# A change to a kernel

A Trainium2 kernel in Tile. Each change is traced through the code before it is run; then its result is given, and at the end why.

## The inputs

From the reference program:

~~~python
D_MODEL = 1024
BATCH = 1
SEQ = 1024
DEPTH = 2
RET_HEADS = 4
RET_DK = 128
RET_DV = 128
RET_CHUNK = 128
ROPE_BASE = 10000.0
GDN_HEADS = 4
GDN_DK = 128
GDN_DV = 128
GDN_CHUNK = 64
SHORT_CONV = 4
RET_WIDTH = RET_HEADS * RET_DV
GDN_WIDTH = GDN_HEADS * GDN_DV
MIX0_OUT = RET_WIDTH + GDN_WIDTH
MIX0_SPLITS = (RET_HEADS * RET_DK, RET_HEADS * RET_DK, RET_WIDTH, RET_WIDTH,
               GDN_HEADS * GDN_DK, GDN_HEADS * GDN_DK, GDN_WIDTH, GDN_WIDTH,
               GDN_HEADS, GDN_HEADS)
MIX0_IN = sum(MIX0_SPLITS)
D_RNN = D_MODEL
LRU_BLOCKS = 8
LRU_BLOCK = D_RNN // LRU_BLOCKS
LRU_CONV = 4
LRU_C = 8.0
D_FF = ((8 * D_MODEL // 3 + 127) // 128) * 128
FFN_CONV = 3
EPS = 1e-6
N_EVEN = (DEPTH + 1) // 2
N_ODD = DEPTH // 2
kernel_name = "hybrid_retention_gdn_rglru_convffn"
~~~

The reference program's inputs, by name, type and shape:

~~~text
x: float32 [1, 1024, 1024]
norm_mix: float32 [2, 1024]
norm_ffn: float32 [2, 1024]
ret_gdn_w_in: float32 [1, 1024, 4104]
gdn_conv_w: float32 [1, 4, 1536]
gdn_a_log: float32 [1, 4]
gdn_dt_bias: float32 [1, 4]
gdn_out_gain: float32 [1, 128]
ret_gdn_w_out: float32 [1, 1024, 1024]
lru_w_in: float32 [1, 1024, 2048]
lru_conv_w: float32 [1, 4, 1024]
lru_conv_b: float32 [1, 1024]
lru_w_a: float32 [1, 8, 128, 128]
lru_b_a: float32 [1, 1024]
lru_w_x: float32 [1, 8, 128, 128]
lru_b_x: float32 [1, 1024]
lru_lambda: float32 [1, 1024]
lru_w_out: float32 [1, 1024, 1024]
ffn_w_up: float32 [2, 1024, 5632]
ffn_conv_w: float32 [2, 3, 5632]
ffn_conv_b: float32 [2, 5632]
ffn_w_down: float32 [2, 2816, 1024]
norm_final: float32 [1024]
~~~

## The kernel

This version passes the check below. Parts that the changes do not touch are left out, as marked.

~~~python
import math
from contextlib import ExitStack
from functools import partial
import numpy as np
import concourse.bacc as _bacc
import concourse.bass as bass
import concourse.tile as tile
from concourse import mybir
from concourse._compat import with_exitstack
from concourse.bass_utils import run_bass_kernel_spmd
F32 = mybir.dt.float32
F32R = mybir.dt.float32r
AF = mybir.ActivationFunctionType
ALU = mybir.AluOpType
AX = mybir.AxisListType
P = 128
T = 1024
D = 1024
KT = D // P
HALF = 512
NCH = T // P
NH = 4
DFF = 2816
NPAIR = DFF // P
EPS = 1e-6
RING = 6
NEG = -1.0e30
COLS = {}
def _col_layout():
    off = 0
    for name, n in (
        ("g_mix0", 8), ("g_mix1", 8), ("g_ffn0", 8), ("g_ffn1", 8), ("g_fin", 8),
        ("gdn_conv", 4 * 12), ("out_gain", 1), ("a_log", 4), ("dt_bias", 4),
        ("lru_conv", 4 * 8), ("lru_cb", 8), ("lru_ba", 8), ("lru_bx", 8), ("lru_lam", 8),
        ("ffn_conv0", 3 * 44), ("ffn_cb0", 44), ("ffn_conv1", 3 * 44), ("ffn_cb1", 44),
    ):
        COLS[name] = (off, n)
        off += n
    return off
NCOLS = _col_layout()
SQ = ["ident", "m_strict", "m_attn", "tri", "tri_c", "rev", "half", "ones"]
def _constants():
    idx = np.arange(P)
    i, j = idx[:, None], idx[None, :]
    sq = {
        "ident": (i == j),
        "m_strict": np.where(i > j, 0.0, NEG),
# ... lines 48 to 53 left out
    }
    squares = np.concatenate([np.asarray(sq[n], np.float32) for n in SQ], axis=1)
    lg = np.log1p(-np.exp2(-5.0 - np.arange(NH)))
    sc = 128.0 ** -0.5
    dmask = np.concatenate(
        [np.where(j >= i, np.exp(lg[h] * np.maximum(j - i, 0)), 0.0) * sc for h in range(NH)], axis=1)
    qdec = np.concatenate(
        [np.broadcast_to(np.exp(lg[h] * (idx + 1.0)) * sc, (P, P)) for h in range(NH)], axis=1)
    ktail = np.stack([np.exp(lg[h] * (P - 1 - idx)) for h in range(NH)], axis=1)
    ret = np.concatenate([dmask, qdec, ktail], axis=1).astype(np.float32)
    half = 64
# ... lines 65 to 70 left out
RET_CD = [float(np.exp(np.log1p(-np.exp2(-5.0 - h)) * P)) for h in range(NH)]
def f32(ap):
    return ap.bitcast(F32)
def bc_mid(ap, n):
    return ap.unsqueeze(1).to_broadcast([ap.shape[0], n, ap.shape[1]])
def bc_last(ap, n):
    return ap.unsqueeze(2).to_broadcast([ap.shape[0], ap.shape[1], n])
class Block:
    def __init__(self, ctx, tc, I, out, stop=None):
        self.ctx, self.tc, self.nc, self.I, self.out = ctx, tc, tc.nc, I, out
        nc = tc.nc
        pool = lambda n, b, **k: ctx.enter_context(tc.tile_pool(name=n, bufs=b, **k))
        self.perm = pool("perm", 1)
        self.wraw_p = pool("wraw", 7)
        self.kept = pool("kept", 6)
        self.wsp = pool("wsp", RING)
        self.tp = pool("tp", 3)
        self.sm = pool("sm", 2)
        self.psum = pool("psum", 4, space=bass.MemoryType.PSUM)
        self.cols = self.perm.tile([P, NCOLS], F32, name="cols")
        nc.sync.dma_start(self.cols, I["cols"])
        self.ident = self.perm.tile([P, P], F32, name="ident")
        self.ones = self.perm.tile([P, 1], F32, name="ones")
        nc.gpsimd.memset(self.ones, 1.0)
        self.npow = self.perm.tile([P, 32], F32, name="npow")
        nc.gpsimd.memset(self.npow, -0.5)
        self.H = [self.perm.tile([P, T], F32, name=f"h{m}") for m in range(KT)]
        self.s1 = self.perm.tile([P, 2, 32, 256], F32R, name="s1")
        self.s1_flat = self.s1.rearrange("p a b c -> p (a b c)")
        self.R = self.perm.tile([P, T], F32, name="R")
        self.halo = [self.perm.tile([P, T + 4], F32, name=f"halo{k}") for k in range(2)]
        for b in self.halo:
            nc.gpsimd.memset(b[:, 0:4], 0.0)
        self.nhalo = 0
        self.npp = 0
        self.lo_engine = nc.gpsimd
        self.has_row = [False, False]
        self.clock, self.timed, self.lanes = 0, [], {}
        self.order, self.loaded, self.qpos = self.quarter_order(), [], 0
        self.loading = self.load_all()
    def open_s2(self, stack):
        self.s2 = stack.enter_context(self.tc.tile_pool(name="s2", bufs=1)).tile([P, 2, 24, 256], F32R, name="s2")
        self.s2_flat = self.s2.rearrange("p a b c -> p (a b c)")
    def slots1(self, i, n=1):
        return self.s1_flat[:, i * HALF:(i + n) * HALF]
    def slots2(self, i, n=1):
        return self.s2_flat[:, i * HALF:(i + n) * HALF]
    def col(self, name, i):
        off, n = COLS[name]
        assert i < n
        return self.cols[:, off + i:off + i + 1]
    def cols_of(self, name):
        off, n = COLS[name]
        return self.cols[:, off:off + n]
    def pp(self, both=False):
        self.npp += 1
        tag = "pc" if both and self.npp % 2 else "pp"
        return self.psum.tile([P, HALF], F32, tag=tag, name="ps")
    def pc(self):
        return self.psum.tile([P, HALF], F32, tag="pc", name="pc")
    def t(self):
        return self.tp.tile([P, T], F32, tag="t", name="t")
    def next_halo(self):
        self.nhalo += 1
        return self.halo[self.nhalo % 2]
    def quarter_order(self):
        o = [(("mix_in", i), 2) for i in (20, 21, 22)] + [(("mix_ab",), 2)]
# ... lines 138 to 140 left out
        o += [(("mix_in", i), 2) for i in (28, 29, 30, 31)]
        out = lambda name, n: [((name + "ab"[u], m), 1) for ms in self.groups(n) for u in range(2) for m in ms]
        o += out("mix_out", 0) + out("mix_out", 1)
        for layer in range(2):
            if layer == 1:
                for i in range(8):
                    o.append((("lru_in", 8 + i), 2))
                    if i >= 1:
                        o.append((("lru_g", i - 1), 1))
                    if i >= 2:
                        o.append((("lru_in", i - 2), 2))
                o += [(("lru_g", 7), 1), (("lru_in", 6), 2), (("lru_in", 7), 2)]
                o += out("lru_out", 0) + out("lru_out", 1)
            o += [((f"ffn_up{layer}", p), 7) for p in range(NPAIR)]
            o += [((f"ffn_w{layer}", c, t), 7) for c in range(2) for t in range(4)]
            o += [x for _ in range(2 + layer) for x in out(f"ffn_d{layer}", 1)]
        return [(key, j) for key, n in o for j in range(n)]
    @staticmethod
    def groups(n):
        return [(0, 1, 2, 3), (4,), (5,), (6,), (7,)] if n == 0 else [(m,) for m in range(KT)]
    def quarter(self, key, j=0, hold=None):
        assert self.order[self.qpos] == (key, j), (self.order[self.qpos], key, j)
        self.qpos += 1
        self.prefetch(self.qpos - 1 if hold is None else hold)
        return self.loaded[self.qpos - 1]
    def prefetch(self, hold):
        while len(self.loaded) < min(hold + RING, len(self.order)):
            self.loaded.append(next(self.loading))
    def unit(self, *key):
        hold = self.qpos
        return [self.quarter(key, j, hold) for j in range(2)]
    def load_all(self):
        seen = len(self.loaded)
        while seen < len(self.order):
            key = self.order[seen][0]
            src = self.I[key[0]]
            if key[0].startswith("ffn_up"):
                for q in self.load_pair(src[key[1]], src[NPAIR + key[1]]):
                    seen += 1
                    yield q
                continue
            if key[0].startswith("ffn_w"):
                c, t = key[1:]
                for q in self.load_pair(src[c, 2 * t], src[c, 2 * t + 1]):
                    seen += 1
                    yield q
                continue
            if key[0] == "mix_ab":
                for i in range(2):
                    seen += 1
                    yield self.split_ab(src[:, i * 32:(i + 1) * 32])
                continue
            for i in key[1:]:
                src = src[i]
            for c in range(0, src.shape[1], HALF):
                w = min(HALF, src.shape[1])
                raw = self.raw()
                self.nc.sync.dma_start(raw[:, 0:w], src[:, c:c + w])
                seen += 1
                yield self.split_quarter(raw, self.lo_engine, w)
    def raw(self):
        return self.wraw_p.tile([P, HALF], F32, tag="raw", name="raw")
    def split_quarter(self, raw, eng, w=HALF):
        hi, lo = (self.wsp.tile([P, HALF], F32R, tag=t, name=t) for t in ("whi", "wlo"))
        self.nc.scalar.copy(hi[:, 0:w], raw[:, 0:w])
        eng.tensor_tensor(lo[:, 0:w], raw[:, 0:w], f32(hi[:, 0:w]), ALU.subtract)
        return hi, lo
    def split_ab(self, src):
        nc = self.nc
        raw = self.raw()[:, 0:32].rearrange("p (k c) -> p k c", k=4)
        nc.sync.dma_start(raw, src.rearrange("p (k c) -> p k c", k=4))
        w = self.wsp.tile([P, HALF], F32R, tag="whi", name="wab")
        w3 = w.rearrange("p (k c) -> p k c", k=4)
        nc.vector.memset(f32(w), 0.0)
        nc.scalar.copy(w3[:, :, 0:8], raw)
        nc.vector.tensor_tensor(w3[:, :, 8:16], raw, f32(w3[:, :, 0:8]), ALU.subtract)
        return w
    def load_pair(self, s1, s2):
        nc = self.nc
        V = nc.vector
        a11, a21, sum1, sum2, a22, a12 = (self.raw() for _ in range(6))
        for t, src, j in ((a11, s1, 0), (a21, s2, 0), (a22, s2, 1), (a12, s1, 1)):
            nc.sync.dma_start(t, src[:, j * HALF:(j + 1) * HALF])
        s = lambda raw: self.split_quarter(raw, V)
        yield s(a11)
        V.tensor_tensor(sum1, a21, a22, ALU.add)
# ... lines 227 to 234 left out
    def mm3(self, ps, whi, wlo, xhi, xlo, start, stop, more=False):
        mm = partial(self.nc.tensor.matmul, skip_group_check=more)
        mm(ps, whi, xhi, start=start, stop=False)
        mm(ps, whi, xlo, start=False, stop=False)
        mm(ps, wlo, xhi, start=False, stop=stop)
    def slot(self, n=1):
        for _ in range(n):
            self.clock += 1
            due = [f for t, f in self.timed if t <= self.clock]
            self.timed = [(t, f) for t, f in self.timed if t > self.clock]
            for f in due:
                f()
            for lane in self.lanes.values():
                if lane["q"] and self.clock % lane["every"] == lane["phase"]:
                    self.step(lane)
    def step(self, lane):
        try:
            next(lane["q"][0])
        except StopIteration:
            lane["q"].pop(0)
            if lane["q"]:
                self.step(lane)
    def after(self, slots, fn):
        self.timed.append((self.clock + slots, fn))
    def lane(self, name, every=1, phase=0):
        self.lanes[name] = {"q": [], "every": every, "phase": phase}
        return self.lanes[name]["q"]
    def flush(self):
        for lane in self.lanes.values():
            while lane["q"]:
                self.step(lane)
        while self.timed:
            due, self.timed = self.timed, []
            for _, f in due:
                f()
    def project(self, unit, evac):
        self.project_n([unit], [evac])
    def project_n(self, units, evacs):
        for n in range(2):
            sl = slice(n * HALF, (n + 1) * HALF)
            ps = [self.pp() for _ in units]
            for k in range(KT):
                c = slice(k % 4 * P, (k % 4 + 1) * P)
                xh, xl = self.X[k][n]
                for u, p in zip(units, ps):
                    hi, lo = u[k // 4]
                    self.mm3(p, hi[:, c], lo[:, c], xh, xl, k == 0, k == KT - 1)
                    self.slot()
            for evac, p in zip(evacs, ps):
# ... lines 284 to 287 left out
    def evac_r(self, dst, off=0):
        def f(n, sl, ps):
            assert self.has_row[n]
            self.nc.vector.tensor_tensor(dst[:, off + sl.start:off + sl.stop], ps, self.R[:, sl], ALU.mult)
        return f
    def norm_step(self, st, k, gain, n):
        nc = self.nc
        sl = slice(n * HALF, (n + 1) * HALF)
        src = self.H[k][:, sl]
        xh, xl = self.X[k][n]
        nc.scalar.activation(xh, src, AF.Copy, scale=self.col(gain, k))
        nc.vector.scalar_tensor_tensor(xl, src, self.col(gain, k), f32(xh), ALU.mult, ALU.subtract)
        self.square_step(st, k, src)
    def square_step(self, st, k, src, w=HALF, on_vector=KT):
        nc = self.nc
        if k in (0, on_vector):
            acc = (st["bufs"][0 if k == 0 else 3] if "bufs" in st else self.t())[:, 0:w]
            nc.scalar.activation(acc, src, AF.Square)
            st.setdefault("acc", []).append(acc)
            return
        if "bufs" in st:
            sq = st["bufs"][1 + k % 2][:, 0:w]
        else:
            if k % 2 or "sq" not in st:
                st["sq"] = self.t()
            sq = st["sq"][:, (k % 2) * HALF:(k % 2) * HALF + w]
        nc.scalar.activation(sq, src, AF.Square)
        eng = nc.vector if k > on_vector else nc.gpsimd
        eng.tensor_tensor(st["acc"][-1], st["acc"][-1], sq, ALU.add)
        if on_vector < k == KT - 2:
            a, b = st["acc"]
            nc.vector.tensor_tensor(b, a, b, ALU.add)
            st["acc"] = [b]
    def norm_tok(self, st, w=HALF):
        nc = self.nc
        n = w // P
        ps = self.pc()
        for c in range(n):
            for i, acc in enumerate(st["acc"]):
                nc.tensor.matmul(ps[:, c:c + 1], acc[:, c * P:(c + 1) * P], self.ones,
                                 start=i == 0, stop=i == len(st["acc"]) - 1)
            yield
        r = self.sm.tile([P, 4], F32, tag="rtok", name="rtok")
        nc.vector.tensor_scalar(r[:, 0:n], ps[:, 0:n], 1.0 / D, EPS, ALU.mult, ALU.add)
        nc.gpsimd.tensor_tensor(r[:, 0:n], r[:, 0:n], self.npow[:, 0:n], ALU.pow)
        st["r"] = r
    def norm_row(self, st, n=None, w=HALF):
        pr = st["row"] = self.pc()
        for c in range(w // P):
            self.nc.tensor.matmul(pr[:, c * P:(c + 1) * P], st["r"][:, c:c + 1].to_broadcast([P, P]), self.ident,
                                  start=True, stop=True)
            yield
        if n is not None:
            self.nc.scalar.copy(self.R[:, n * HALF:(n + 1) * HALF], pr)
    def norm_rest(self, st, n, gap):
        yield from self.norm_tok(st)
        yield from range(gap)
        yield from self.norm_row(st, n)
        self.has_row[n] = True
    @staticmethod
    def run(gen):
        for _ in gen:
            pass
    def steps(self, slots, gen, every=1):
        def go():
            try:
                next(gen)
            except StopIteration:
                return
            self.after(every, go)
        self.after(slots, go)
    def part(self, ys, name, groups, sl, each):
        w = sl.stop - sl.start
        n, c0 = divmod(sl.start, HALF)
        for ms in groups:
            ps = {m: self.pp(both=True)[:, 0:w] for m in ms}
            for u in range(2):
                for m in ms:
                    hi, lo = self.quarter((name + "ab"[u], m))
                    nk = min(4, len(ys) - 4 * u)
                    for kt in range(nk):
                        c = slice(kt * P, (kt + 1) * P)
                        yh, yl = (a[:, c0:c0 + w] for a in ys[4 * u + kt][n])
                        self.mm3(ps[m], hi[:, c], lo[:, c], yh, yl, u == 0 and kt == 0, u == 1 and kt == nk - 1)
                        self.slot()
                    if u == 1:
                        h = self.H[m][:, sl]
                        self.nc.vector.tensor_tensor(h, ps[m], h, ALU.add)
                        each(m, h)
    def down_norm(self, ys, name, gain, groups, then):
        self.has_row = [False, False]
        for n in range(2):
            st = {}
            self.part(ys, name, groups(n), slice(n * HALF, (n + 1) * HALF), lambda m, h: then(n, st, m, h))
    def down_x(self, ys, name, gain):
        def then(n, st, m, h):
            self.norm_step(st, m, gain, n)
            if m == KT - 1:
                self.steps((9, 7)[n], self.norm_rest(st, n, 3))
        self.down_norm(ys, name, gain, lambda n: self.groups(1), then)
    def down_pairs(self, ys, name, gain):
        self.build, self.built = {}, [0, 0]
        def then(n, st, m, h):
            st["bufs"] = [self.halo[n][:, 4 + HALF:]] + [b[:, 4:4 + HALF] for b in self.halo] + \
                [self.R[:, n * HALF:(n + 1) * HALF]]
            self.square_step(st, m, h, on_vector=5)
            if m == KT - 1:
                self.build[n] = self.pair_operands(st, n, gain, (4, 3)[n])
                self.steps((5, 8)[n], self.build[n])
        self.down_norm(ys, name, gain, self.groups, then)
    def place1(self, q):
        return [(self.slots1(16 * n + 2 * q), self.slots1(16 * n + 2 * q + 1)) for n in range(2)]
    def place2(self, q):
        return [(self.slots2(12 * n + 2 * q), self.slots2(12 * n + 2 * q + 1)) for n in range(2)]
    def split(self, src, places):
        for n in range(2):
            self.split_half(src[:, n * HALF:(n + 1) * HALF], places[n])
        return places
    def split_half(self, src, place, eng=None):
        hi, lo = place
        self.nc.scalar.copy(hi, src)
        (eng or self.nc.vector).tensor_tensor(lo, src, f32(hi), ALU.subtract)
    def load_split(self, src, places, eng=None):
        for n in range(2):
            raw = self.raw()
            self.nc.sync.dma_start(raw, src[:, n * HALF:(n + 1) * HALF])
            self.split_half(raw, places[n], eng if n else None)
        return places
    def pair_operands(self, st, n, gain, gap):
        nc = self.nc
        V, A = nc.vector, nc.scalar
        b11, b22, b12 = (self.t().rearrange("p (k c) -> p k c", k=4) for _ in range(3))
        def scaled(dst, i, j):
            for k in range(4):
                c = slice(n * HALF + j * 256, n * HALF + j * 256 + 256)
                A.activation(dst[:, k, :], self.H[4 * i + k][:, c], AF.Copy, scale=self.col(gain, 4 * i + k))
        def normal(dst, j):
            V.tensor_tensor(dst, dst, bc_mid(row[:, j * 256:j * 256 + 256], 4), ALU.mult)
        self.run(self.norm_tok(st))
        scaled(b11, 0, 0)
        scaled(b22, 1, 1)
        scaled(b12, 0, 1)
        yield from range(gap)
        self.run(self.norm_row(st))
        row = (self.R[:, 0:HALF], self.halo[1][:, 4 + HALF:4 + T])[n]
        A.copy(row, st["row"])
        def put(o, src):
            hi, lo = (self.operand(o)[:, n, e:e + 4, :] for e in (0, 4))
            A.copy(hi, src)
            V.tensor_tensor(lo, src, f32(hi), ALU.subtract)
            self.built[n] += 1
        sub = lambda out, a, b: V.tensor_tensor(out, a, b, ALU.subtract)
        w = lambda: range(3 - 2 * n)
        normal(b11, 0)
        normal(b12, 1)
        yield from w()
        put(0, b11)
        sub(b11, b12, b11)
        yield from w()
        put(1, b11)
        normal(b22, 1)
        yield from w()
        sub(b11, b22, b11)
        put(2, b11)
        yield from w()
        put(3, b22)
        sub(b12, b22, b12)
        yield from w()
        put(4, b12)
        b21 = b22
        scaled(b21, 1, 0)
        normal(b21, 0)
        yield from w()
        put(5, b21)
        yield from w()
        sub(b11, b21, b11)
        put(6, b11)
    def operand(self, o):
        t, o = (self.s2, o) if o < 3 else (self.s1, o - 3)
        return t[:, :, o * 8:o * 8 + 8, :]
    BANK = "ACACABA"
    def pair_products(self, layer, p, then=None):
        key = (f"ffn_up{layer}", p)
        sums, banks = self.pair_sums(), {}
        for o in range(7):
            sums(o, self.pair_product(banks, o, self.quarter(key, o)))
            if then:
                then(o)
    def pair_halves(self, layer, p):
        key = (f"ffn_up{layer}", p)
        first = self.qpos
        sums = [self.pair_sums(n) for n in range(2)]
        banks = [{}, {}]
        q = {}
        for n, o in [(0, o) for o in range(6)] + [(1, 0), (1, 1), (0, 6)] + [(1, o) for o in range(2, 7)]:
# ... lines 483 to 487 left out
            if n == 1:
                self.prefetch(first + 1 + o)
    def pair_product(self, banks, o, quarter, n=None):
        hi, lo = quarter
        bank = self.BANK[o]
# ... lines 493 to 503 left out
    def pair_sums(self, n=None):
        V, A = self.nc.vector, self.nc.scalar
# ... lines 506 to 508 left out
        kept = {}
        def sums(o, ps):
            if o < 3:
                kept[o] = self.kept.tile([P, HALF], F32, tag="kept", name="kept")[:, 0:w]
                A.copy(kept[o], ps)
            elif o == 6:
                A.copy(dst(1, 0), v(ps))
            else:
                i, j, k = {3: (0, 1, 2), 4: (1, 1, 1), 5: (0, 0, 0)}[o]
                V.tensor_tensor(dst(i, j), v(ps), v(kept[k]), ALU.add)
        return sums
    def pair_added(self, t):
        V = self.nc.vector
        h = lambda i, j: self.H[2 * t + i].rearrange("p (h n c) -> p h n c", h=2, n=2)[:, :, j, :]
        to = ((0, 0), (1, 1), (0, 1), (0, 1), (1, 1), (0, 0), (1, 0))
        def sums(o, ps):
            V.tensor_tensor(h(*to[o]), ps.rearrange("p (h c) -> p h c", c=256), h(*to[o]), ALU.add)
        return sums
    def ffn(self, layer, gain):
        nc, I = self.nc, self.I
        V, A = nc.vector, nc.scalar
        y_dram = self.tc.dram_tile([NPAIR, P, T], F32, name=f"yf_dram{layer}")
        s_dram = self.tc.dram_tile([2, 4, 4, P, HALF], F32, name=f"sf_dram{layer}")
        def conv(tile_i, buf):
            t = self.t()
            w = lambda j: self.col(f"ffn_conv{layer}", 3 * tile_i + j)
            A.activation(t, buf[:, 2:2 + T], AF.Identity, scale=w(0), bias=self.col(f"ffn_cb{layer}", tile_i))
            for j in (1, 2):
                V.scalar_tensor_tensor(t, buf[:, 2 + j:2 + j + T], w(j), t, ALU.mult, ALU.add)
            return t
        blocks = lambda ap: ap.rearrange("p (n j c) -> p n j c", n=2, j=2)
        halves = lambda ap: ap.rearrange("p (n c) -> p n c", n=2)
        place = {1: 0, 4: 1, 2: 2, 6: 3}
# ... lines 542 to 577 left out
        def gate(p):
            tg = conv(p, self.halo[0])
            A.activation(tg, tg, AF.Silu)
            return tg
        def hidden(p, tg):
            tv = conv(NPAIR + p, self.halo[1])
            V.tensor_tensor(tg, tg, tv, ALU.mult)
            nc.sync.dma_start(y_dram[p], tg)
            if p < 16:
                store_sums(p, tg)
        for p in range(NPAIR):
            tg = []
            def after(o):
                if p < NPAIR - 1:
                    if o == 5:
                        tg.append(gate(p))
                elif o:
                    for q in (0, 1) if o == 1 else (o,):
                        load_set(0, q)
            if p == 0:
                self.pair_halves(layer, p)
                after(5)
            else:
                self.pair_products(layer, p, after)
            if p < NPAIR - 1:
                hidden(p, tg[0])
        ys = {}
        for c in range(2):
            for t in range(4):
                sums, banks = self.pair_added(t), {}
                for o in range(7):
                    sums(o, self.pair_product(banks, o, self.quarter((f"ffn_w{layer}", c, t), o)))
                    if (c, t) == (1, 3) and o in (1, 2):
                        for p in range(16, 20) if o == 1 else (20, 21):
                            ys[p] = self.load_split(y_dram[p], self.place2(p - 16))
                    if (c, t) == (0, 3) and o:
                        for q in (0, 1) if o == 1 else (o,):
                            load_set(1, q)
                if (c, t) == (0, 0):
                    hidden(NPAIR - 1, gate(NPAIR - 1))
        last = [ys[p] for p in range(16, NPAIR)]
        if gain is None:
            self.final(last, f"ffn_d{layer}")
        else:
            self.down_x(last, f"ffn_d{layer}", gain)
    def final(self, ys, name):
        nc = self.nc
        V = nc.vector
        def scale(st, sl, k, pr, eng=V):
            h = self.H[k][:, sl]
            if eng is V:
                V.scalar_tensor_tensor(h, h, self.col("g_fin", k), pr, ALU.mult, ALU.mult)
            else:
                nc.scalar.activation(h, h, AF.Copy, scale=self.col("g_fin", k))
                eng.tensor_tensor(h, h, pr, ALU.mult)
            nc.sync.dma_start(self.out[k * P:(k + 1) * P, sl], h)
        def part(t0, w, left):
            sl = slice(t0, t0 + w)
            st = {}
            def each(m, h):
                self.square_step(st, m, h, w, on_vector=4 if t0 > 0 else KT)
                for f in left.get(m, ()):
                    f()
            self.part(ys, name, self.groups(1), sl, each)
            return st, sl
        run = self.run
        s0 = part(0, 512, {})
        R0 = self.R[:, 0:HALF]
        s1 = part(512, 256, {2: [lambda: run(self.norm_tok(s0[0]))], 6: [lambda: run(self.norm_row(s0[0], 0))]})
        late = {k: [lambda k=k: scale(*s0, k, R0, nc.gpsimd if k % 2 else V)] for k in range(KT)}
        late[2].append(lambda: run(self.norm_tok(s1[0], 256)))
        late[4].append(lambda: run(self.norm_row(s1[0], w=256)))
        pr = lambda st: st["row"][:, 0:256]
        for k in range(5, KT):
            late[k] += [lambda j=j: scale(*s1, j, pr(s1[0])) for j in range(3 * (k - 5), min(3 * (k - 4), KT))]
        s2 = part(768, 256, late)
        run(self.norm_tok(s2[0], 256))
        run(self.norm_row(s2[0], w=256))
        for k in range(KT):
            scale(*s2, k, pr(s2[0]))
        self.flush()
    def rglru(self, gain):
        nc, I = self.nc, self.I
        V, A = nc.vector, nc.scalar
        sm = lambda name: self.perm.tile([P, 8], F32, name=name)
        sp = sm("sp")
        nl = sm("nl")
        V.tensor_scalar(nl, self.cols_of("lru_lam"), -1.0, None, ALU.mult)
        self.softplus(sp, nl, sm, "l")
        sp2 = sm("sp2")
        V.tensor_scalar(sp2, sp, 2.0, None, ALU.mult)
        spm4 = sm("spm4")
        V.tensor_scalar(spm4, sp, -4.0, None, ALU.mult)
        ba, bx = sm("ba"), sm("bx")
        V.tensor_scalar(ba, self.cols_of("lru_ba"), 0.5, None, ALU.mult)
        V.tensor_scalar(bx, self.cols_of("lru_bx"), 0.5, None, ALU.mult)
        xr, st = {}, {}
        stack = ExitStack()
        pool = stack.enter_context(self.tc.tile_pool(name="lru", bufs=1))
        us = pool.tile([P, 8 * HALF], F32, name="us")
        xs = pool.tile([P, 4 * T], F32R, name="xs")
        nu = [0]
        def u():
            nu[0] = (nu[0] + 1) % 8
            return us[:, nu[0] * HALF:(nu[0] + 1) * HALF]
        xbuf = {}
        def proj_x(i):
            unit = self.unit("lru_in", 8 + i)
            xbuf[i] = self.next_halo()
            self.project(unit, self.evac_r(xbuf[i], 4))
        def stage_x(i):
            buf = xbuf.pop(i)
            x = self.t()
            w = lambda j: self.col("lru_conv", 4 * i + j)
            A.activation(x, buf[:, 1:1 + T], AF.Identity, scale=w(0), bias=self.col("lru_cb", i))
            for j in (1, 2, 3):
                V.scalar_tensor_tensor(x, buf[:, 1 + j:1 + j + T], w(j), x, ALU.mult, ALU.add)
            xh, xl = (xs[:, (2 * (i % 2) + j) * T:(2 * (i % 2) + j + 1) * T] for j in range(2))
            self.split_half(x, (xh, xl))
            xr[i] = x, xh, xl
        def stage_g(i):
            x, xh, xl = xr.pop(i)
            hi, lo = self.quarter(("lru_g", i))
            hs = self.t()
            th = {}
            for n in range(2):
                sl = slice(n * HALF, (n + 1) * HALF)
                for q, b in ((0, ba), (1, bx)):
                    t = u()
                    c = slice(q * P, (q + 1) * P)
                    ps = self.pc()
                    self.mm3(ps, hi[:, c], lo[:, c], xh[:, sl], xl[:, sl], True, True)
                    A.activation(t, ps, AF.Tanh, scale=0.5, bias=b[:, i:i + 1])
                    th[n, q] = t
# ... lines 712 to 716 left out
            for n in range(2):
                sl = slice(n * HALF, (n + 1) * HALF)
                sq, tx, a = th[n, 0], th[n, 1], th[n, 2]
                V.scalar_tensor_tensor(tx, tx, 1.0, x[:, sl], ALU.add, ALU.mult)
                A.activation(sq, sq, AF.Sqrt)
                V.scalar_tensor_tensor(sq, a, 1.0, sq, ALU.add, ALU.mult)
                V.scalar_tensor_tensor(tx, tx, 0.5, sq, ALU.mult, ALU.mult)
                V.tensor_tensor_scan(hs[:, sl], a, tx, 0.0 if n == 0 else hs[:, HALF - 1:HALF], ALU.mult, ALU.add)
            st[i] = hs
        def stage_y(i):
            hs = st.pop(i)
            unit = self.unit("lru_in", i)
            def evac(n, sl, ps):
                g = u() if i < 6 else self.halo[i % 2][:, 4 + sl.start:4 + sl.stop]
                V.tensor_tensor(g, ps, self.R[:, sl], ALU.mult)
                A.activation(g, g, AF.Gelu_apprx_tanh)
                V.tensor_tensor(hs[:, sl], g, hs[:, sl], ALU.mult)
            self.project(unit, evac)
            if i < 6:
                nc.sync.dma_start(self.y_dram[i], hs)
            return hs
# ... lines 738 to 748 left out
        stage_g(7)
        stack.close()
        self.open_s2(self.ctx)
        ys = [self.load_split(self.y_dram[i], self.place2(i)) for i in range(4)]
        hs = [stage_y(6), stage_y(7)]
        ys += [self.load_split(self.y_dram[4 + i], self.place1(i)) for i in range(2)]
        ys += [self.split(hs[i], self.place1(2 + i)) for i in range(2)]
        self.down_pairs(ys, "lru_out", gain)
    def softplus(self, out, x, small, tag):
        nc = self.nc
        V = nc.vector
# ... lines 760 to 774 left out
    def mix0(self, gain):
        tc = self.tc
        self.q_dram = tc.dram_tile([NCH, P, HALF], F32, name="q_dram")
        self.v_dram = tc.dram_tile([NCH, P, HALF], F32, name="v_dram")
        self.gc_dram = tc.dram_tile([NH, NCH, P], F32, name="gc_dram")
        self.l_dram = tc.dram_tile([P, 32, 32], F32, name="l_dram")
        self.t_dram = tc.dram_tile([2, P, 32, 32], F32, name="t_dram")
        self.y_dram = tc.dram_tile([8, P, T], F32, name="y_dram")
        self.g_dram = tc.dram_tile([NH, P, T], F32, name="g_dram")
        self.og = self.perm.tile([P, 1], F32, name="og")
        self.nc.vector.tensor_scalar(self.og, self.col("out_gain", 0), 0.5, None, ALU.mult)
        self.X = [[(self.slots1(4 * k + n), self.slots1(4 * k + 2 + n)) for n in range(2)] for k in range(KT)]
        with tc.tile_pool(name="l0", bufs=1) as pool:
            gd = self._mix0(pool.tile([P, 24 * HALF], F32, name="l0"))
        self.s2_stack = ExitStack()
        self.open_s2(self.s2_stack)
        self._mix0_out(gain, gd)
    def gate2(self, unit):
        g = self.t()
        self.project(unit, self.evac_r(g))
        th = self.t()
        self.nc.scalar.activation(th, g, AF.Tanh, scale=0.5)
        self.nc.vector.scalar_tensor_tensor(g, th, 1.0, g, ALU.add, ALU.mult)
        return g
    def _mix0(self, room):
        tc, nc, I = self.tc, self.nc, self.I
        V, A, G, PE = nc.vector, nc.scalar, nc.gpsimd, nc.tensor
        H = self.H
# ... lines 803 to 813 left out
        def tmp2(name, n=1):
            p = places[name]
            if isinstance(p, tuple):
                turn[name] = turn.get(name, 0) + 1
                p = p[turn[name] % 2]
            return slots(p, n)
        used = [0]
        def carve(n):
            used[0] += n
            assert used[0] <= 4 * HALF
            return room[:, used[0] - n:used[0]]
        csq = carve((len(SQ) - 1) * P)
        sq = {n: csq[:, i * P:(i + 1) * P] for i, n in enumerate(SQ[1:])}
        small = lambda name: carve(32)
        hn = lambda t: t.rearrange("p (h n) -> p h n", h=NH)
        col = lambda t, h, n: t[:, h * NCH + n:h * NCH + n + 1]
        beta, gcc, ngcc, egc, ekt, cen, cdec = (small(n) for n in ("beta", "gcc", "ngcc", "egc", "ekt", "cen", "cdec"))
        def gates():
# ... lines 832 to 874 left out
        def conv_unit(kind, h):
            return self.unit("mix_in", {"q": 16, "k": 20, "v": 24}[kind] + h)
        def conv_tail(kind, h, buf, dst):
            ti = {"q": 0, "k": 4, "v": 8}[kind] + h
            c = self.t()
            w = lambda j: self.col("gdn_conv", 4 * ti + j)
            A.activation(c, buf[:, 1:1 + T], AF.Copy, scale=w(0))
            for j in (1, 2, 3):
                V.scalar_tensor_tensor(c, buf[:, 1 + j:1 + j + T], w(j), c, ALU.mult, ALU.add)
            th = self.t() if dst is None else dst
            A.activation(th, c, AF.Tanh, scale=0.5)
            V.scalar_tensor_tensor(th, th, 1.0, c, ALU.add, ALU.mult)
            return th
        def conv_head(kind, h, dst):
            unit = conv_unit(kind, h)
            buf = self.next_halo()
            self.project(unit, self.evac_r(buf, 4))
            return conv_tail(kind, h, buf, dst)
        K, L = H[0:4], H[4:8]
# ... lines 894 to 924 left out
        def coefs(h):
            c = slice(h * NCH, (h + 1) * NCH)
            G.tensor_tensor(rk[:, c], ssk[:, c], self.npow[:, 0:NCH], ALU.pow)
            V.scalar_tensor_tensor(ck[:, c], sb[:, c], -1.0, egc[:, c], ALU.mult, ALU.mult)
            V.scalar_tensor_tensor(cv[:, c], rk[:, c], 0.5, beta[:, c], ALU.mult, ALU.mult)
        def subst_load():
            lb = tmp2("lb", 2).rearrange("p (i j) -> p i j", i=32)
            nc.sync.dma_start(lb, self.l_dram)
            tb = tmp2("tb", 2).rearrange("p (i j) -> p i j", i=32)
            V.memset(tb, 0.0)
            V.memset(tmp2("tb", 2)[:, 0:1024:33], 1.0)
            tt = tmp2("tt", 2).rearrange("p (i j) -> p i j", i=32)
            return lb, tb, tt
        def subst_step(lb, tb, tt, j):
            m = 31 - j
            t = tt.rearrange("p i j -> p (i j)")[:, 0:m * (j + 1)].rearrange("p (i c) -> p i c", i=m)
            V.tensor_tensor(t, lb[:, j + 1:32, j:j + 1].to_broadcast([P, m, j + 1]),
                            tb[:, j:j + 1, 0:j + 1].to_broadcast([P, m, j + 1]), ALU.mult)
            V.tensor_tensor(tb[:, j + 1:32, 0:j + 1], tb[:, j + 1:32, 0:j + 1], t, ALU.subtract)
        def subst_store(lb, tb, tt):
            nc.sync.dma_start(self.t_dram[0], tb)
            V.tensor_copy(tt, tb.rearrange("p i j -> p j i"))
            nc.sync.dma_start(self.t_dram[1], tt)
# ... lines 948 to 1003 left out
        def qnorm(h, s):
            p = self.pc()
            for n in range(NCH):
                PE.matmul(p[:, n:n + 1], s[:, n * P:(n + 1) * P], self.ones, start=True, stop=True)
            V.tensor_scalar(irho[:, h * NCH:(h + 1) * NCH], p[:, 0:NCH], 4.0 * EPS, 128.0 * EPS, ALU.add, ALU.mult)
        def normalise(o, eps, ydst, i):
            s = tmp2(f"osq{i}")
            A.activation(s, o, AF.Square)
            v = self.sm.tile([P, 4], F32, tag="ov", name="ov", bufs=4)
# ... lines 1013 to 1020 left out
            def post():
                p = self.pc()
                for h in range(4):
                    PE.transpose(p[:, hs(h)], on[:, hs(h)], self.ident)
                A.copy(s, p)
                nc.sync.dma_start(ydst, ps4(s) if len(ydst.shape) == 3 else s)
# ... lines 1027 to 1089 left out
        def rot_head(ti):
            unit = self.unit("mix_in", ti)
            r = self.t()
            def evac(n, sl, ps):
                V.tensor_tensor(r[:, sl], ps, cosr[:, sl], ALU.mult)
                t = tmp2("rt")
                V.tensor_tensor(t[0:64, :], ps[64:128, :], sinr[0:64, sl], ALU.mult)
                V.tensor_tensor(t[64:128, :], ps[0:64, :], sinr[64:128, sl], ALU.mult)
                G.tensor_tensor(r[:, sl], r[:, sl], t, ALU.add)
            self.project(unit, evac)
            return r
        def ret_half(h, i, q, k, v):
# ... lines 1102 to 1115 left out
            vt = tmp2("rvt")
            A.copy(vt, p)
            yield
            p = self.pc()
# ... lines 1120 to 1135 left out
                PE.matmul(o[:, hs(c)], sc[:, hs(c)], vt[:, hs(c)], start=n == 0, stop=True)
                if n == 0:
                    V.tensor_copy(s1, kv[:, hs(c)])
                elif n < NCH - 1:
                    V.scalar_tensor_tensor(s1, s0, RET_CD[h], kv[:, hs(c)], ALU.mult, ALU.add)
            normalise(o, None, self.y_dram[h][:, sl], 1)
        gdn = self.lane("gdn", 2, 0)
        warm, ps = self.t(), self.pc()
        G.memset(warm[:, 0:P], 0.0)
        for _ in range(24):
            PE.matmul(ps[:, 0:P], warm[:, 0:P], warm[:, 0:P], start=True, stop=True)
        halo3 = slots(4, 3)[:, 0:T + 4]
        G.memset(halo3[:, 0:4], 0.0)
        bufs = self.halo + [halo3]
        raws = [[self.raw() if h < 2 else self.R[:, i * HALF:(i + 1) * HALF] for i in range(2)] for h in range(3)]
        units = [[tuple(self.wsp.tile([P, HALF], F32R, tag=t, name=t) for t in ("whi", "wlo")) for _ in range(2)]
                 for _ in range(3)]
        self.loaded, self.qpos = [q for u in units for q in u], 6
        def load_w(i):
            for h in range(3):
                raw, (hi, lo) = raws[h][i], units[h][i]
                nc.sync.dma_start(raw, I["mix_in"][20 + h][:, i * HALF:(i + 1) * HALF])
                A.copy(hi, raw)
                V.tensor_tensor(lo, raw, f32(hi), ALU.subtract)
        for n in range(2):
            sl = slice(n * HALF, (n + 1) * HALF)
            st = {}
            for k in range(KT):
                if n == 0 and k in (0, 4):
                    load_w(k // 4)
                nc.sync.dma_start(H[k][:, sl], I["xT"][k * P:(k + 1) * P, sl])
                self.norm_step(st, k, "g_mix0", n)
            if n == 0:
                nc.sync.dma_start(self.ident, I["squares"][:, 0:P])
                nc.sync.dma_start(csq, I["squares"][:, P:])
            self.steps(12 + 24 * n, self.norm_rest(st, n, 2))
        self.project_n(units, [self.evac_r(b, 4) for b in bufs])
        self.prefetch(6)
        for h in range(3):
            conv_tail("k", h, bufs[h], H[h])
        gdn += [gates()]
        self.step(self.lanes["gdn"])
        for h in range(3):
# ... lines 1179 to 1181 left out
        def subst():
            yield from range(3)
            sub = subst_load()
            yield from range(2)
            for j in range(31):
                subst_step(*sub, j)
                yield
            subst_store(*sub)
            yield from range(8)
# ... lines 1191 to 1209 left out
        S = [tmp2("S0"), tmp2("S1")]
# ... lines 1211 to 1213 left out
        nc.scalar.dma_start(retc, I["retc"])
        cosr, sinr = (b[:, 4:4 + T] for b in self.halo)
        nc.scalar.dma_start(cosr, I["rope"][:, 0:T])
        nc.scalar.dma_start(sinr, I["rope"][:, T:2 * T])
# ... lines 1218 to 1228 left out
            self.project(unit, self.evac_r(v))
            ret += [ret_half(h, i, q, k, v) for i in range(2)]
        gd = self.gate2(self.unit("mix_in", 28))
        self.flush()
        self.lanes = {}
        return gd
    def _mix0_out(self, gain, gd):
        nc, I = self.nc, self.I
        V = nc.vector
        order = (4, 5, 6, 0, 7, 1, 2, 3)
        places = [self.place2(i) for i in range(4)] + [self.place1(i) for i in range(4)]
        for k in range(KT):
            nc.sync.dma_start(self.H[k], I["xT"][k * P:(k + 1) * P, :])
        ys = {}
        def gate(y):
            if y < 4:
                g = self.t()
                nc.sync.dma_start(g, self.g_dram[y])
            else:
                g = gd if y == 4 else self.gate2(self.unit("mix_in", 24 + y))
            s = self.t()
            nc.sync.dma_start(s, self.y_dram[y])
            V.scalar_tensor_tensor(g, g, 0.5 if y < 4 else self.og, s, ALU.mult, ALU.mult)
            ys[y] = self.split(g, places[order.index(y)])
        for y in order:
            gate(y)
        self.down_pairs([ys[y] for y in order], "mix_out", gain)
def _units_up(w):
    n = w.shape[1] // P
    return np.ascontiguousarray(w.reshape(KT, P, n, P).transpose(2, 1, 0, 3)).reshape(n, P, KT * P)
def _units_down(name, w):
    n = w.shape[0] // P
    x = w.reshape(n, P, KT, P).transpose(2, 1, 0, 3)
    return {name + q: np.ascontiguousarray(y).reshape(KT, P, -1) for q, y in (("a", x[:, :, :4]), ("b", x[:, :, 4:]))}
def _cols(a):
    a = np.asarray(a)
    return a.reshape(-1, P).T
def _taps(w):
    w = np.asarray(w)
    return w.reshape(w.shape[0], -1, P).transpose(2, 1, 0).reshape(P, -1)
def _inputs(a):
    squares, ret, rope = _constants()
    bcast = lambda v: np.broadcast_to(np.asarray(v).reshape(1, -1), (P, v.size))
    cols = {
        "g_mix0": _cols(a["norm_mix"][0]), "g_mix1": _cols(a["norm_mix"][1]),
        "g_ffn0": _cols(a["norm_ffn"][0]), "g_ffn1": _cols(a["norm_ffn"][1]),
        "g_fin": _cols(a["norm_final"]),
        "gdn_conv": _taps(a["gdn_conv_w"][0]), "out_gain": _cols(a["gdn_out_gain"][0]),
        "a_log": bcast(a["gdn_a_log"][0]), "dt_bias": bcast(a["gdn_dt_bias"][0]),
        "lru_conv": _taps(a["lru_conv_w"][0]), "lru_cb": _cols(a["lru_conv_b"][0]),
# ... lines 1279 to 1300 left out
@with_exitstack
def kernel_body(ctx: ExitStack, tc: tile.TileContext, ins, out: bass.AP):
    b = Block(ctx, tc, ins, out)
    b.mix0("g_ffn0")
    b.ffn(0, "g_mix1")
    b.s2_stack.close()
    b.rglru("g_ffn1")
    b.ffn(1, None)
def kernel(x, norm_mix, norm_ffn, ret_gdn_w_in, gdn_conv_w, gdn_a_log, gdn_dt_bias, gdn_out_gain,
# ... lines 1310 to 1314 left out
    aps = {n: nc.dram_tensor(f"in_{n}_dram", v.shape, mybir.dt.from_np(v.dtype), kind="ExternalInput").ap()
           for n, v in arrays.items()}
    out = nc.dram_tensor("out_0_dram", (D, T), F32, kind="ExternalOutput").ap()
# ... lines 1318 to 1322 left out
~~~

## The check

Each version is built for the chip and then run in the instruction-level simulator with its race detector on. The run must end, and the outputs must be finite and agree with the reference within bounds. A version can fail by a data race, a semaphore race, a deadlock, NaN or inf, wrong values, a read of memory that it has not written, or a refusal by the build. The simulator fills memory that was never written with NaN and refuses most reads of bytes that still belong to an earlier tile. Tile gives a tile its slot at its first write; tiles of one tag take their slots in the order in which the code first writes them, while other ready work may be reordered; a deadlock over slots is found when the kernel is built. The race detector takes semaphore waits and drains, with what follows from them, as order. Queue order serves between TensorE's matmuls and transposes, except in the row-tile case below; on another engine it does not order a compute instruction's write after an earlier compute instruction's read, whatever the distance. It also counts as data races, when nothing orders them, two engines on one PSUM bank and 32-partition quadrant, reads included; two matmuls from different row tiles of one tiling mode into one bank and quadrant; and two Pool instructions in which different Q7 cores both read or both write the same 16 partitions, the cores being counted from each operand's start partition. A wait on an engine's compute instruction covers its earlier compute instructions. Most reads of SBUF or PSUM bytes last written under another tensor's name are refused, padding included.

## Change 1, to the kernel above

~~~diff
--- before.py
+++ after.py
@@ -88,7 +88,8 @@
         self.sm = pool("sm", 2)
         self.psum = pool("psum", 4, space=bass.MemoryType.PSUM)
         self.cols = self.perm.tile([P, NCOLS], F32, name="cols")
-        nc.sync.dma_start(self.cols, I["cols"])
+        self.ngain = COLS["gdn_conv"][0]
+        nc.sync.dma_start(self.cols[:, 0:self.ngain], I["cols"][:, 0:self.ngain])
         self.ident = self.perm.tile([P, P], F32, name="ident")
         self.ones = self.perm.tile([P, 1], F32, name="ones")
         nc.gpsimd.memset(self.ones, 1.0)
@@ -153,7 +154,8 @@
                 o += out("lru_out", 0) + out("lru_out", 1)
             o += [((f"ffn_up{layer}", p), 7) for p in range(NPAIR)]
             o += [((f"ffn_w{layer}", c, t), 7) for c in range(2) for t in range(4)]
-            o += [x for _ in range(2 + layer) for x in out(f"ffn_d{layer}", 1)]
+            if layer == 0:
+                o += [x for _ in range(2) for x in out("ffn_d0", 1)]
         return [(key, j) for key, n in o for j in range(n)]
     @staticmethod
     def groups(n):
@@ -205,6 +207,13 @@
         self.nc.scalar.copy(hi[:, 0:w], raw[:, 0:w])
         eng.tensor_tensor(lo[:, 0:w], raw[:, 0:w], f32(hi[:, 0:w]), ALU.subtract)
         return hi, lo
+    def load_kept(self, src, i):
+        w = src.shape[1]
+        raw = self.raw()[:, 0:w]
+        self.nc.sync.dma_start(raw, src)
+        place = [self.slots1(j)[:, 0:w] for j in (i, i + 1)]
+        self.split_half(raw, place)
+        return place
     def split_ab(self, src):
         nc = self.nc
         raw = self.raw()[:, 0:32].rearrange("p (k c) -> p k c", k=4)
@@ -297,13 +306,13 @@
         xh, xl = self.X[k][n]
         nc.scalar.activation(xh, src, AF.Copy, scale=self.col(gain, k))
         nc.vector.scalar_tensor_tensor(xl, src, self.col(gain, k), f32(xh), ALU.mult, ALU.subtract)
-        self.square_step(st, k, src)
-    def square_step(self, st, k, src, w=HALF, on_vector=KT):
+        return src
+    def square_step(self, st, k, src, w=HALF):
         nc = self.nc
-        if k in (0, on_vector):
-            acc = (st["bufs"][0 if k == 0 else 3] if "bufs" in st else self.t())[:, 0:w]
+        if k == 0:
+            acc = (st["bufs"][0] if "bufs" in st else self.t())[:, 0:w]
             nc.scalar.activation(acc, src, AF.Square)
-            st.setdefault("acc", []).append(acc)
+            st["acc"] = [acc]
             return
         if "bufs" in st:
             sq = st["bufs"][1 + k % 2][:, 0:w]
@@ -312,12 +321,10 @@
                 st["sq"] = self.t()
             sq = st["sq"][:, (k % 2) * HALF:(k % 2) * HALF + w]
         nc.scalar.activation(sq, src, AF.Square)
-        eng = nc.vector if k > on_vector else nc.gpsimd
-        eng.tensor_tensor(st["acc"][-1], st["acc"][-1], sq, ALU.add)
-        if on_vector < k == KT - 2:
-            a, b = st["acc"]
-            nc.vector.tensor_tensor(b, a, b, ALU.add)
-            st["acc"] = [b]
+        if k == KT - 1:
+            st["acc"].append(sq)
+        else:
+            nc.vector.tensor_tensor(st["acc"][0], st["acc"][0], sq, ALU.add)
     def norm_tok(self, st, w=HALF):
         nc = self.nc
         n = w // P
@@ -356,14 +363,19 @@
                 return
             self.after(every, go)
         self.after(slots, go)
-    def part(self, ys, name, groups, sl, each):
+    def part(self, ys, name, groups, sl, each, kept=None):
         w = sl.stop - sl.start
         n, c0 = divmod(sl.start, HALF)
         for ms in groups:
             ps = {m: self.pp(both=True)[:, 0:w] for m in ms}
             for u in range(2):
                 for m in ms:
-                    hi, lo = self.quarter((name + "ab"[u], m))
+                    if kept is None:
+                        hi, lo = self.quarter((name + "ab"[u], m))
+                    else:
+                        if (u, m) not in kept:
+                            kept[u, m] = self.load_kept(self.I[name + "ab"[u]][m], 4 * m + 2 * u)
+                        hi, lo = kept[u, m]
                     nk = min(4, len(ys) - 4 * u)
                     for kt in range(nk):
                         c = slice(kt * P, (kt + 1) * P)
@@ -381,16 +393,15 @@
             self.part(ys, name, groups(n), slice(n * HALF, (n + 1) * HALF), lambda m, h: then(n, st, m, h))
     def down_x(self, ys, name, gain):
         def then(n, st, m, h):
-            self.norm_step(st, m, gain, n)
+            self.square_step(st, m, self.norm_step(st, m, gain, n))
             if m == KT - 1:
                 self.steps((9, 7)[n], self.norm_rest(st, n, 3))
         self.down_norm(ys, name, gain, lambda n: self.groups(1), then)
     def down_pairs(self, ys, name, gain):
         self.build, self.built = {}, [0, 0]
         def then(n, st, m, h):
-            st["bufs"] = [self.halo[n][:, 4 + HALF:]] + [b[:, 4:4 + HALF] for b in self.halo] + \
-                [self.R[:, n * HALF:(n + 1) * HALF]]
-            self.square_step(st, m, h, on_vector=5)
+            st["bufs"] = [self.halo[n][:, 4 + HALF:]] + [b[:, 4:4 + HALF] for b in self.halo]
+            self.square_step(st, m, h)
             if m == KT - 1:
                 self.build[n] = self.pair_operands(st, n, gain, (4, 3)[n])
                 self.steps((5, 8)[n], self.build[n])
@@ -429,8 +440,7 @@
         scaled(b12, 0, 1)
         yield from range(gap)
         self.run(self.norm_row(st))
-        row = (self.R[:, 0:HALF], self.halo[1][:, 4 + HALF:4 + T])[n]
-        A.copy(row, st["row"])
+        row = st["row"]
         def put(o, src):
             hi, lo = (self.operand(o)[:, n, e:e + 4, :] for e in (0, 4))
             A.copy(hi, src)
@@ -635,11 +645,12 @@
             sl = slice(t0, t0 + w)
             st = {}
             def each(m, h):
-                self.square_step(st, m, h, w, on_vector=4 if t0 > 0 else KT)
+                self.square_step(st, m, h, w)
                 for f in left.get(m, ()):
                     f()
-            self.part(ys, name, self.groups(1), sl, each)
+            self.part(ys, name, self.groups(1), sl, each, kept)
             return st, sl
+        kept = {}
         run = self.run
         s0 = part(0, 512, {})
         R0 = self.R[:, 0:HALF]
@@ -659,7 +670,10 @@
     def rglru(self, gain):
         nc, I = self.nc, self.I
         V, A = nc.vector, nc.scalar
-        sm = lambda name: self.perm.tile([P, 8], F32, name=name)
+        xr, st = {}, {}
+        stack = ExitStack()
+        pool = stack.enter_context(self.tc.tile_pool(name="lru", bufs=1))
+        sm = lambda name: pool.tile([P, 8], F32, name=name)
         sp = sm("sp")
         nl = sm("nl")
         V.tensor_scalar(nl, self.cols_of("lru_lam"), -1.0, None, ALU.mult)
@@ -671,9 +685,6 @@
         ba, bx = sm("ba"), sm("bx")
         V.tensor_scalar(ba, self.cols_of("lru_ba"), 0.5, None, ALU.mult)
         V.tensor_scalar(bx, self.cols_of("lru_bx"), 0.5, None, ALU.mult)
-        xr, st = {}, {}
-        stack = ExitStack()
-        pool = stack.enter_context(self.tc.tile_pool(name="lru", bufs=1))
         us = pool.tile([P, 8 * HALF], F32, name="us")
         xs = pool.tile([P, 4 * T], F32R, name="xs")
         nu = [0]
@@ -1142,7 +1153,7 @@
         gdn = self.lane("gdn", 2, 0)
         warm, ps = self.t(), self.pc()
         G.memset(warm[:, 0:P], 0.0)
-        for _ in range(24):
+        for _ in range(14):
             PE.matmul(ps[:, 0:P], warm[:, 0:P], warm[:, 0:P], start=True, stop=True)
         halo3 = slots(4, 3)[:, 0:T + 4]
         G.memset(halo3[:, 0:4], 0.0)
@@ -1159,13 +1170,17 @@
                 V.tensor_tensor(lo, raw, f32(hi), ALU.subtract)
         for n in range(2):
             sl = slice(n * HALF, (n + 1) * HALF)
-            st = {}
+            st, src = {}, {}
             for k in range(KT):
-                if n == 0 and k in (0, 4):
-                    load_w(k // 4)
                 nc.sync.dma_start(H[k][:, sl], I["xT"][k * P:(k + 1) * P, sl])
-                self.norm_step(st, k, "g_mix0", n)
+                src[k] = self.norm_step(st, k, "g_mix0", n)
+                if n == 0 and k in (0, 3):
+                    load_w(k // 3)
+                if k:
+                    self.square_step(st, k - 1, src[k - 1])
+            self.square_step(st, KT - 1, src[KT - 1])
             if n == 0:
+                nc.sync.dma_start(self.cols[:, self.ngain:], I["cols"][:, self.ngain:])
                 nc.sync.dma_start(self.ident, I["squares"][:, 0:P])
                 nc.sync.dma_start(csq, I["squares"][:, P:])
             self.steps(12 + 24 * n, self.norm_rest(st, n, 2))
~~~

### Trace

1. Hunks in order.
 - `__init__`: the `cols` DMA is cut to columns 0 to `self.ngain`; the rest gets no write here.
 - `quarter_order`: the `ffn_d1` quarters leave the ring.
 - `load_kept`: new; one `raw` tile, two slots of `s1`.
 - `norm_step` returns `src`. `square_step` loses `on_vector`; the adds move to VectorE, and the k = 7 square stays as a second accumulator.
 - `part`: new argument `kept`, slots 4m+2u and 4m+2u+1 of `s1`.
 - `down_x`, `down_pairs`: new call, and a shorter `bufs`.
 - `pair_operands`: `row` is the PSUM tile (tag `pc`) instead of a copy.
 - `final`: `kept` is one dict for three parts.
 - `rglru`: the `sm` tiles move from `perm` to pool `lru`.
 - `_mix0`: 14 warm matmuls instead of 24; `load_w` at k = 0 and 3; squares one trip later; second `cols` DMA after the n = 0 trips.

2. The split of `cols`, with numbers. `_col_layout` places five gains of 8 first, so `COLS["gdn_conv"][0]` is 40. Then `gdn_conv` takes 48 columns (40 to 87), `out_gain` is column 88, `a_log` is 89 to 92, and so on. The first DMA writes columns 0 to 39. Columns 40 and up are written only by `nc.sync.dma_start(self.cols[:, self.ngain:], I["cols"][:, self.ngain:])`, inside `_mix0`, after the n = 0 loop.

3. Who reads columns from 40 up, in code order? The five gains lie below 40, so `norm_step` with `g_mix0` (columns 0 to 7) is covered by the first DMA. `conv_tail` reads `gdn_conv` after `project_n`, hence after the second DMA in the code. The body of `gates()` is partly left out, but its generator is first stepped after `conv_tail`, also later than the DMA. `rglru` and `ffn` come later still.

4. One reader remains: `mix0`. It runs `self.nc.vector.tensor_scalar(self.og, self.col("out_gain", 0), 0.5, None, ALU.mult)` and only afterwards enters `with tc.tile_pool(name="l0", bufs=1)` and calls `self._mix0(...)`. So the VectorE read of column 88 is traced before the DMA that writes column 88. Could dependency tracking still put the DMA first? It follows the access history in code order: the read has no earlier writer of column 88, and the later DMA is a write after a read, so it waits for the read. The read therefore comes first on every schedule, and nothing else in the printed code writes column 88. The kernel makes the `Block` and calls `mix0` straight away, so no earlier call writes it either. The left-out `__init__` text in the printed kernel is complete around `cols`; it holds no other load. The value read is the simulator's fill, NaN, and `og` then scales the gates of y = 4 to 7 in `_mix0_out`. This is a read of never-written memory.

5. `square_step` and tag `t` (3 buffers). In `_mix0`, n = 0 leaves its accumulator and the k = 7 tile live until `norm_tok`, which is traced in `project_n` at slot 12. For n = 1 the accumulator takes the third slot, and the k = 1 square wants a fourth. Is that a cycle? `norm_tok` for n = 0 needs those two tiles and the `pc` bank, and the matmuls of k = 0 to 3 traced ahead of it need X of n = 0 and the weights; none of these needs an n = 1 square. Other ready work may be placed first, so the slots come free. No cycle shows.

6. The same question in `final`: `s0` keeps two tiles until m = 2 of the second part, where `norm_tok(s0[0])` runs. The m = 1 square of that part waits for them, while the matmuls and the `h` adds of m = 0 to 2 do not use tag `t`. It closes as in step 5.

7. `row = st["row"]`: does the bank outlive its slot? For n = 0, `w()` gives 3 yields and the last read, `normal(b21, 0)`, comes after four of them, 12 slots. One m of `part` takes 8 slots and one bank, every other one `pc`, so at most two new `pc` tiles arrive, below the three that remain. For n = 1 the wait is 1 each, 4 slots. `normal` has one PSUM input, `dst` being in SBUF, and the Trainium skill allows VectorE at most one tensor input from PSUM. Legal.

8. `down_pairs`: `bufs` for n = 0 are halo 0's upper half and both lower halves; for n = 1, halo 1's upper half and both lower halves. k = 7 puts `sq` in `bufs[2]`, which `norm_tok` reads as an accumulator before reuse in the code. Tracked as ordinary tile accesses.

9. `kept`: m = 7, u = 1 gives slots 30 and 31; `s1` holds 2·32·256/512 = 32. The last part's operands lie in `s2` through `place2`, slots up to 23 of 24. Unit b has 2 k-tiles, so `w` is 256 and `c` stops at 256. The old pair operands in `s1` are read before the overwrite, and the tile history orders that. `ffn_d1` is gone from `order`, and `part` no longer calls `quarter` when `kept` is given, so the assertion in `quarter` holds.

10. `rglru`: the `sm` tiles are used by the stages up to `stage_g(7)`, which precedes `stack.close()`; the left-out lines there are not guessed at. The warm matmul count only shortens a loop whose result is not shown to be read. `load_w(3 // 3)` is `load_w(1)`, so both halves of the weights still load.

11. Weighing: steps 5 to 10 close or stay quiet. Step 4 is certain on every schedule and occurs at the kernel's start: `og` is computed from column 88 of `cols`, which has not been written. NaN in the output would be its consequence, but the first fault is the read itself. The forecast is a failure by a read of unwritten memory.

Verdict before the run: it reads memory that it has not written, or goes out of bounds (chance of passing: 3 in 100).

### Result

The version read memory that it had not written, or went out of bounds.

~~~text
RuntimeError: Attempt to read data for sbuf tensor cols_76 (id: 6) accessed memory that's uninitialized
~~~

## Trying a fix

Step 4 found it: `cols_76` is `self.cols`, whose `out_gain` column 88 the `self.og` line in `mix0` reads before the second DMA. A repair must compute `og` after that DMA; moving the read keeps the split of the load.

~~~diff
--- before.py
+++ after.py
@@ -794,5 +794,4 @@
         self.g_dram = tc.dram_tile([NH, P, T], F32, name="g_dram")
         self.og = self.perm.tile([P, 1], F32, name="og")
-        self.nc.vector.tensor_scalar(self.og, self.col("out_gain", 0), 0.5, None, ALU.mult)
         self.X = [[(self.slots1(4 * k + n), self.slots1(4 * k + 2 + n)) for n in range(2)] for k in range(KT)]
         with tc.tile_pool(name="l0", bufs=1) as pool:
@@ -1187,4 +1186,5 @@
         self.project_n(units, [self.evac_r(b, 4) for b in bufs])
         self.prefetch(6)
+        V.tensor_scalar(self.og, self.col("out_gain", 0), 0.5, None, ALU.mult)
         for h in range(3):
             conv_tail("k", h, bufs[h], H[h])
~~~

Column 88 then has a writer before its read in code order, so the read waits for the DMA, and `og` is still ready before `_mix0_out`. `self.og` keeps its own place in `perm`; only its first write comes later, and no total grows. A left-out reader ahead of the load, or a fault in the slots of tag `t` or the PSUM `row`, could still show. Steps 5 to 10 make that the smaller risk. Chance of passing: 85 in 100.

The patched version passed the check.

The run confirms the forecast: the patched version passed the check, and it was not run on a chip. The patch cures the fault, because `og` is now computed from a column that the second load has written. It gives up no part of change 1 and adds only the order that this read needs. The sentence before the run that a repair must compute `og` after that DMA is too strict: loading column 88 before the `og` line would also give the read its writer. No other printed place needs the same mending. The hunks were run only together, so none is proven alone.

## Why change 1 failed

Tile takes dependencies from the access history in code order. A read traced before the write of its bytes does not wait for that write; the write waits for the read. Before the change, the single load of all of `cols` in `__init__` protected the `og` line in `mix0`.

The patched version traces the same operation after `self.prefetch(6)` in `_mix0`, behind the second load and ahead of the gates in `_mix0_out`. A chip would be harmed by the failing version too: by the code, `og` would be made from whatever SBUF held, and it scales the gates of y = 4 to 7. Not run there.

The trace in hindsight. The forecast before the first run was right, and step 4 decided it by following the one early reader back to its missing writer. Recounted, `ngain` 40, column 88, and slots 30 and 31 of 32 hold.

Step 4 has one false phrase: "The left-out `__init__` text in the printed kernel is complete around `cols`". No marked gap stands inside `__init__` as printed, so there is no left-out text there; the finding stands.

Step 7 miscounts the waits. In `pair_operands` five `yield from w()` stand between `normal(b11, 0)` and `normal(b21, 0)`, not four, so the last read of `row` comes 15 slots later for n = 0 and 5 for n = 1, not 12 and 4. For n = 0, 15 slots still meet at most two starts of an m, so the bound of two new `pc` tiles holds.

Step 3 rested on the partly left-out `gates`, and step 10 on left-out lines of `rglru`. The doubts over tag `t`, the PSUM `row`, `kept` and the `lru` pool in steps 5 to 10 are settled for the check by the patched version, which keeps those lines; it has no second fault that the check found.

To carry over. When one load of a packed constant tile is split and part of it moved later, list every reader of the late columns in trace order, including small setup operations in the caller, and check that each is traced after the new load.
